# A change to a kernel

A Trainium2 kernel in raw Bass. Each change is traced through the code before it is run; then its result is given, and at the end why.

## The inputs

From the reference program:

~~~python
D_MODEL = 1024
BATCH = 1
SEQ = 256
DEPTH = 1
DEC_BATCH = 1
DEC_SEQ = 1024
PAST_LEN = 128
D_MIX = D_MODEL
POOL_WIDTH = D_MIX // 2
POOL_WINDOWS = (2, 4, 8, 16)
POOL_GROUP = POOL_WIDTH // len(POOL_WINDOWS)
MLSTM_WIDTH = D_MIX - POOL_WIDTH
MLSTM_HEADS = 4
MLSTM_HEAD_DIM = MLSTM_WIDTH // MLSTM_HEADS
CHUNK = 128
N_GATE_COLS = 4 * MLSTM_HEADS
OFF_POOL = 0
OFF_Q = OFF_POOL + POOL_WIDTH
OFF_K = OFF_Q + MLSTM_WIDTH
OFF_V = OFF_K + MLSTM_WIDTH
OFF_O = OFF_V + MLSTM_WIDTH
OFF_G = OFF_O + MLSTM_WIDTH
P_IN = OFF_G + N_GATE_COLS
N_GROUPS = 4
EXPERTS_PER_GROUP = 8
N_EXPERTS = N_GROUPS * EXPERTS_PER_GROUP
TOP_K_INNER = 2
D_EXPERT = D_MODEL // 2
MOE_BLOCK = 128
EPS = 1e-6
kernel_name = "hymba_pool_mlstm_hmoe_encoder"
_drawn_inputs = setup_inputs
def setup_inputs(seed: int = 0) -> dict:
    key = jax.random.key(seed)
    ks = jax.random.split(key, 20)
    f32 = jnp.float32
    nrm = lambda k, shape, s: jax.random.normal(k, shape, f32) * s
    H = MLSTM_HEADS
    i_bias = nrm(ks[6], (DEPTH, 2 * H), 0.1)
    f_bias = jnp.tile(jnp.linspace(3.0, 6.0, H, dtype=f32), 2)[None, :] + nrm(ks[7], (DEPTH, 2 * H), 0.1)
    return {
        "x_prompt": nrm(ks[0], (BATCH, SEQ, D_MODEL), 1.0),
        "x_sample": nrm(ks[1], (DEC_BATCH, DEC_SEQ, D_MODEL), 1.0),
        "norm1_g": 1.0 + nrm(ks[2], (DEPTH, D_MODEL), 0.05),
        "w_in": nrm(ks[3], (DEPTH, D_MODEL, P_IN), D_MODEL ** -0.5),
        "pool_w": nrm(ks[4], (DEPTH, len(POOL_WINDOWS), POOL_GROUP, POOL_GROUP), POOL_GROUP ** -0.5),
        "pool_scale": 1.0 + nrm(ks[5], (DEPTH, POOL_WIDTH), 0.1),
        "gate_b": jnp.concatenate([i_bias, f_bias], axis=-1),
        "head_norm_g": 1.0 + nrm(ks[8], (DEPTH, MLSTM_WIDTH), 0.05),
        "w_out": nrm(ks[9], (DEPTH, D_MIX, D_MODEL), D_MIX ** -0.5),
        "norm2_g": 1.0 + nrm(ks[10], (DEPTH, D_MODEL), 0.05),
        "router_group_w": nrm(ks[11], (DEPTH, D_MODEL, N_GROUPS), D_MODEL ** -0.5),
        "router_group_b": nrm(ks[12], (DEPTH, N_GROUPS), 0.01),
        "router_expert_w": nrm(ks[13], (DEPTH, D_MODEL, N_GROUPS, EXPERTS_PER_GROUP), D_MODEL ** -0.5),
        "router_expert_b": nrm(ks[14], (DEPTH, N_GROUPS, EXPERTS_PER_GROUP), 0.01),
        "expert_w_gate": nrm(ks[15], (DEPTH, N_EXPERTS, D_MODEL, D_EXPERT), D_MODEL ** -0.5),
        "expert_w_up": nrm(ks[16], (DEPTH, N_EXPERTS, D_MODEL, D_EXPERT), D_MODEL ** -0.5),
        "expert_w_down": nrm(ks[17], (DEPTH, N_EXPERTS, D_EXPERT, D_MODEL), D_EXPERT ** -0.5),
        "final_norm_g": 1.0 + nrm(ks[18], (D_MODEL,), 0.05),
    }
def setup_inputs(seed=0):
    import zlib
    import numpy as np
    out = dict(_drawn_inputs(seed))
    spreads = {}
    factors = {'router_group_b': 3.399, 'router_expert_b': 3.554}
    for name, (base, spread) in spreads.items():
        noise = np.random.default_rng([zlib.crc32(name.encode()), seed]).standard_normal(out[name].shape)
        drawn = base * np.exp(spread * noise) if base else spread * noise
        out[name] = __import__('jax').numpy.asarray(drawn.astype(out[name].dtype))
    for name, factor in factors.items():
        out[name] = (out[name] * factor).astype(out[name].dtype)
    return out
~~~

## The kernel

This version passes the check below. Parts that the changes do not touch are left out, as marked.

~~~python
from contextlib import ExitStack
import numpy as np
import concourse.bass as bass
from concourse import mybir
F32 = mybir.dt.float32
F32R = mybir.dt.float32r
BF16 = mybir.dt.bfloat16
I32 = mybir.dt.int32
ALU = mybir.AluOpType
ACT = mybir.ActivationFunctionType
AX = mybir.AxisListType
P = 128
KB = 1024
EPS = 1e-6
MASKED = -1e30
def build(nc, x_prompt, x_sample, norm1_g, w_in, pool_w, pool_scale, gate_b, head_norm_g, w_out,
          norm2_g, router_group_w, router_group_b, router_expert_w, router_expert_b,
          expert_w_gate, expert_w_up, expert_w_down, final_norm_g, y_prompt, y_sample):
    S0, D = x_prompt.shape[1:]
    S1 = x_sample.shape[1]
    T = S0 + S1
    NT = T // P
    C0 = S0 // P
    KD = D // P
    NG = pool_w.shape[1]
    WINDOWS = (2, 4, 8, 16)
    H = head_norm_g.shape[1] // P
    PW, MW = NG * P, H * P
    GR = router_group_w.shape[2]
    EPG = router_expert_w.shape[3]
    E = GR * EPG
    F = expert_w_gate.shape[3]
    KF = F // P
    NL = GR + E
    CAP = T
    SEGS = [(0, 512), (512, 512), (1024, 256)]
    assert (NT, KD, NG, H, KF, E) == (10, 8, 4, 4, 4, 32) and D == 1024
    xn2_dram = nc.dram_tensor("xn2_scratch", (T, D), F32).ap()
    y_dram = nc.dram_tensor("expert_rows", (2 * T + P, D), F32).ap()
    list_dram = nc.dram_tensor("row_lists", (E * CAP, 1), I32).ap()
    pooled_dram = nc.dram_tensor("pooledT", (PW, T), F32).ap()
    ogate_dram = nc.dram_tensor("ogateT", (MW, T), F32).ap()
    def tokens(t, a, b):
        return (a[0, t * P:(t + 1) * P, :] if t < C0 else b[0, (t - C0) * P:(t - C0 + 1) * P, :])
    base = (nc.sbuf_base + 63) // 64 * 64
    top = [base]
    def at(name, off, shape, dt):
        return nc.alloc_sbuf_tensor_at(name, shape, dt, offset=off)
    def const(name, shape, dt=F32):
        size = int(np.prod(shape[1:])) * (2 if dt == BF16 else 4)
        off = top[0]
        top[0] += (size + 31) // 32 * 32
        return at(name, off, shape, dt)
# ... lines 54 to 66 left out
    rbias = const("rbias", [P, NL])
# ... lines 68 to 79 left out
    rt = at("rt", top[0] - 4 * T, [P, 512], F32)
# ... lines 81 to 100 left out
    PADW = 8 + S0 + 8 + S1 + 8
# ... lines 102 to 114 left out
    END = V0 + 8 * KB
# ... lines 116 to 127 left out
    def cbuf(name, shape, dt=F32):
        off = c_off[0]
        c_off[0] += (int(np.prod(shape[1:])) * 4 + 31) // 32 * 32
        return at(name, off, shape, dt)
# ... lines 132 to 142 left out
    def mbuf(name, shape, dt=F32):
        off = m_off[0]
        m_off[0] += (int(np.prod(shape[1:])) * 4 + 31) // 32 * 32
        return at(name, off, shape, dt)
    NST, NRG = 12, 6
# ... lines 148 to 160 left out
    row_g = mbuf("row_g", [P, 2], I32)
# ... lines 162 to 164 left out
    NF = 6
# ... lines 166 to 168 left out
    psum = nc.alloc_psum_tensor("psum", [P, 8, 512], F32)
    def two(i):
        return psum[:, i:i + 2, :]
    ctx = ExitStack()
    with ctx:
        ctx.enter_context(nc.allow_non_contiguous_dma(reason="one word to a partition"))
        def sem(name):
            return ctx.enter_context(nc.semaphore(name))
# ... lines 177 to 191 left out
            sem(n) for n in ("kq_ready", "nm_ready", "uk_done", "wgt_done", "s_done", "kv_ready", "num_done", "state_done", "h_done"))
        wo_load = [sem(f"wo_load{i}") for i in range(2)]
        wohi_done, wolo_done = sem("wohi_done"), sem("wolo_done")
        c_in = [sem(f"c_in{i}") for i in range(2)]
        g2_in = sem("g2_in")
        xc_in = [sem(f"xc_in{i}") for i in range(2)]
        hsum_done, hss_done, hroot_done, hrecip_done, hn_done, hT_ready, mixf_done, mixhi_done, mixlo_done = (
            sem(n) for n in ("hsum_done", "hss_done", "hroot_done", "hrecip_done", "hn_done", "hT_ready", "mixf_done",
                             "mixhi_done", "mixlo_done"))
        out_ready, x1_done, x1root_done, xn2_done, xn2T_ready, xn2T_done, logits_ready = (
            sem(n) for n in ("out_ready", "x1_done", "x1root_done", "xn2_done", "xn2T_ready", "xn2T_done", "logits_ready"))
        xn2_out = [sem(f"xn2_out{i}") for i in range(2)]
        list_out = [sem(f"list_out{i}") for i in range(2)]
        chosen_done, rank_ready, slots_done, count_ready, rounds_done, wexp_done, wts_done = (
            sem(n) for n in ("chosen_done", "rank_ready", "slots_done", "count_ready", "rounds_done", "wexp_done",
                             "wts_done"))
        e_load = [sem(f"e_load{i}") for i in range(NST)]
        ehi_done, elo_done, piece_used, row_load, row_done, rows_copied, gx_load, ext_ready, exhi_done, exlo_done = (
            sem(n) for n in ("ehi_done", "elo_done", "piece_used", "row_load", "row_done", "rows_copied", "gx_load",
                             "ext_ready", "exhi_done", "exlo_done"))
        sg_done, h_ready, ht_ready, hthi_done, htlo_done, y_left, y_right, y_out, row_step = (
            sem(n) for n in ("sg_done", "h_ready", "ht_ready", "hthi_done", "htlo_done", "y_left", "y_right", "y_out",
                             "row_step"))
        f_in = [sem(f"f_in{i}") for i in range(NF)]
        f_out = [sem(f"f_out{i}") for i in range(3)]
        gf_in, f_sum, f_root, f_done = sem("gf_in"), sem("f_sum"), sem("f_root"), sem("f_done")
        pool_past = sem("pool_past")
        dve_step, act_step = sem("dve_step"), sem("act_step")
        block = ctx.enter_context(nc.Block())
        U, G, O, K, Q, VV = 0, NG, NG + 1, NG + 1 + H, NG + 1 + 2 * H, NG + 1 + 3 * H
        NSL = VV + H
        COL = {U: 0, Q: PW, K: PW + MW, VV: PW + 2 * MW, O: PW + 3 * MW}
        GATES = PW + 4 * MW
        N_EDGE = sum(w - 1 for w in WINDOWS)
        N_CONST = 20
# ... lines 227 to 232 left out
        NPROJ = len(proj)
        last_use = {m: n + 1 for n, (_, m, _) in enumerate(proj)}
        def act_results(n):
            return sum(kind in "ukq" for kind, _, _ in proj[:n])
        def bank_free(eng, n):
            if n < 4:
                return
            m = n - 4
            if m < NPROJ and proj[m][0] == "g":
                eng.wait_ge(gates_took, proj[m][2] + 1)
            elif m < NPROJ and proj[m][0] == "o":
                eng.wait_ge(ev_full, place["o", proj[m][1] - O, proj[m][2]] + 1)
            elif m < NPROJ:
                eng.wait_ge(act_took, act_results(m + 1))
            else:
                eng.wait_ge(v_took, m - NPROJ + 1)
# ... lines 249 to 255 left out
        def chunk_of(step, back):
            if not back:
                return step
            return C0 - 1 - step if step < C0 else NT - 1 - (step - C0)
        NU = 4 * NT
        def unit(n):
            step, pair, d = n // 4, n // 2 % 2, n % 2
            return step, pair, d, chunk_of(step, d)
        def complete_after(t):
            return 4 * (C0 if t < C0 else max(t, NT - 1 + C0 - t) + 1)
        order = sorted(range(NT), key=complete_after)
        EARLY = NT - 4
        def carries(step):
            return step not in (C0 - 1, NT - 1)
        def wait(eng, s, value):
            if not isinstance(value, int) or value >= 1:
                eng.wait_ge(s, value)
        def load_half_steps(eng):
            eng.wait_ge(rounds_done, 1)
            return eng.value_load(half_steps[0:1, 0:1], min_val=0, max_val=E // 2 * (NT - 1)) + E // 2
        def gu_piece(i, c):
            if isinstance(i, int) and i == 0:
                return c, c, c % NRG, 1
            return 12 * i - 4 + c, (8 + c) % NST, (2 + c) % NRG, i + c // 4
        def down_piece(i, c):
            return 12 * i + 4 + c, 4 + c, (4 + c) % NRG, i + 1
        def last_piece(i, c):
            return 12 * i + 8 + c, 8 + c, (2 + c) % NRG, i + 1
        @block.sync
        def _(sp):
# ... lines 286 to 339 left out
            def piece_in(piece, src, d2):
                number, slot, _, _ = piece
                wait(sp, elo_done, number - NST + 1)
                dst = e_st[:, slot, :, :]
                sp.dma_start(dst if d2 else dst.rearrange("p a n -> p (a n)"), src).then_inc(e_load[slot], 16)
            def gu_in(i, c):
                w = expert_w_up if c % 2 else expert_w_gate
                kk = 2 * (c // 2)
                piece_in(gu_piece(i, c), w[0, bass.ds(i % E, 1), :, :]
                         .rearrange("a (p k) n -> p (a k) n", k=KD)[:, kk:kk + 2, :], True)
            def down_in(piece, e, c):
                piece_in(piece, expert_w_down[0, bass.ds(e % E, 1), :, :]
                         .rearrange("a (p k) n -> p (a k) n", k=KF)[:, c, :], False)
            sp.wait_ge(hss_done, NT)
            for c in range(4):
                gu_in(0, c)
            sp.wait_ge(out_ready, NT)
            sp.wait_ge(x1root_done, NT)
            for c in range(4, 8):
                gu_in(0, c)
            n_half = load_half_steps(sp)
            def step(i):
                for c in range(8):
                    gu_in(i, c)
                for c in range(4):
                    down_in(down_piece(i, c), i - 1, c)
            step(1)
            with sp.Fori(1, n_half) as j:
                step(2 * j)
                step(2 * j + 1)
            last = 2 * n_half - 1
            for c in range(4):
                down_in(last_piece(last, c), last, c)
            sp.wait_ge(y_out, 32 * n_half)
            sp.dma_start(gf_b[:, :], final_norm_g.rearrange("(a d) -> a d", a=1).broadcast_to([P, D])).then_inc(gf_in, 16)
            for t in range(NT):
                if t >= NF:
# ... lines 377 to 386 left out
        def _(pool):
            def x_in_tile(t):
                if t >= 3:
                    pool.wait_ge(xn_done, t - 2)
                pool.dma_start(x_in[:, t % 3, :], tokens(t, x_prompt, x_sample)).then_inc(x_load[t % 3], 16)
# ... lines 392 to 429 left out
            pool.iota(ramp_i[:, 0:EPG], pattern=[[-1, EPG]], base=EPG, channel_multiplier=0).then_inc(pool_step, 1)
            pool.iota(ramp_i[:, EPG:EPG + E], pattern=[[CAP, E]], base=0, channel_multiplier=0).then_inc(pool_step, 1)
            pool.wait_ge(pool_step, 9)
            pool.tensor_copy(ramp[:, :], ramp_i[:, 0:EPG]).then_inc(consts_done, 1)
            pool.tensor_copy(ebase[:, :], ramp_i[:, EPG:EPG + E]).then_inc(consts_done, 1)
            pool.dma_start(list_dram.rearrange("(q n) a -> q (n a)", q=80), sentinel[:, :]).then_inc(list_set, 16)
            for i, (kind, c, s) in enumerate(ring):
                a, n = SEGS[s]
# ... lines 438 to 441 left out
            for t in order:
                pool.wait_ge(h_done, complete_after(t))
                pool.tensor_tensor(h_fb[:, 0, t, :], h_fb[:, 0, t, :], h_fb[:, 1, t, :], ALU.add).then_inc(hsum_done, 1)
            def entries_out(i):
                pool.wait_ge(slots_done, i + 1)
                for k in range(2):
                    pool.indirect_dma_start(
                        out=list_dram, out_offset=bass.IndirectOffsetOnAxis(ap=slot_i[:, i, k:k + 1], axis=0),
                        in_=rowval[:, k, order[i]:order[i] + 1], in_offset=None).then_inc(list_out[i % 2], 16)
            for i, t in enumerate(order):
                pool.wait_ge(xn2_done, i + 1)
                pool.dma_start(xn2_dram[t * P:(t + 1) * P, :], xn2[:, i % 2, :]).then_inc(xn2_out[i % 2], 16)
                if i >= 3:
                    entries_out(i - 3)
            for i in range(NT - 3, NT):
                entries_out(i)
            for i in range(2):
                pool.wait_ge(list_out[i], 16 * NT)
                pool.wait_ge(xn2_out[i], 16 * (NT // 2))
            def rows_in(i, b):
                wait(pool, rows_copied, i - 1)
                wait(pool, ext_ready, i - 1)
                pool.sem_inc(pool_past, 1)
                pool.dma_start(row_raw[:, b:b + 1],
                               list_dram[bass.ds((i % E) * CAP + (i // E) * P, P), :]).then_inc(row_load, 16)
                pool.wait_ge(row_done, i + 1)
                pool.sem_inc(pool_past, 1)
                pool.indirect_dma_start(
                    out=gx[:, b, :], out_offset=None, in_=xn2_dram,
                    in_offset=bass.IndirectOffsetOnAxis(ap=row_g[:, b:b + 1], axis=0)).then_inc(gx_load, 16)
            def rows_out(i, b):
                pool.wait_ge(y_left, i + 1)
                pool.wait_ge(y_right, i + 1)
                pool.sem_inc(pool_past, 1)
                pool.indirect_dma_start(
                    out=y_dram, out_offset=bass.IndirectOffsetOnAxis(ap=row_s[:, b:b + 1], axis=0),
                    in_=yo[:, b, :], in_offset=None).then_inc(y_out, 16)
                pool.wait_ge(y_out, 16 * (i + 1))
            rows_in(0, 0)
            rows_in(1, 1)
            rows_in(2, 0)
            n_half = load_half_steps(pool)
            with pool.Fori(1, n_half) as j:
                rows_in(2 * j + 1, 1)
                rows_out(2 * j - 2, 0)
                rows_in(2 * j + 2, 0)
                rows_out(2 * j - 1, 1)
            rows_out(2 * n_half - 2, 0)
            rows_out(2 * n_half - 1, 1)
        @block.tensor
        def _(pe):
            def product3(out, a, b, start, stop):
                (a_hi, a_lo), (b_hi, b_lo) = a, b
                pe.matmul(out, a_hi, b_hi, start=start, stop=False)
                pe.matmul(out, a_hi, b_lo, start=False, stop=False)
                return pe.matmul(out, a_lo, b_hi, start=False, stop=stop)
            def x_transposes(t):
                pe.wait_ge(xn_done, t + 1)
                if t >= 2:
                    pe.wait_ge(xlo_done, t - 1)
                for k in range(KD):
                    last = pe.transpose(psum[:, 4 + 2 * (t % 2) + k // 4, (k % 4) * P:(k % 4 + 1) * P],
                                        xn[:, t % 2, k:D:KD], ident[:, :])
                last.then_inc(xt_ready, 1)
# ... lines 506 to 607 left out
            def h_transposes(i):
                pe.wait_ge(hn_done, i + 1)
                if i >= 1:
                    pe.wait_ge(mixf_done, i)
                for k in range(H):
                    last = pe.transpose(psum[:, 4, k * P:(k + 1) * P], h_fb[:, 0, order[i], k * P:(k + 1) * P],
                                        ident[:, :])
                last.then_inc(hT_ready, 1)
            def out_rows(t, half):
                if half == 0:
                    pe.wait_ge(mixlo_done, t + 1)
                    if t >= 2:
                        pe.wait_ge(x1_done, t - 1)
                for k in range(KD):
                    c = slice(half * 512, (half + 1) * 512)
                    last = product3(psum[:, 2 * (t % 2) + half, :], (mix_hi[:, t % 2, k, :], mix_lo[:, t % 2, k, :]),
                                    (wo_hi[:, k, c], wo_lo[:, k, c]), k == 0, k == KD - 1)
                if half == 1:
                    last.then_inc(out_ready, 1)
            def xn2_transposes(t):
                pe.wait_ge(xn2_done, t + 1)
                if t >= 1:
                    pe.wait_ge(xn2T_done, t)
                for k in range(KD):
                    last = pe.transpose(psum[:, 5 + k // 4, (k % 4) * P:(k % 4 + 1) * P], xn2[:, t % 2, k:D:KD],
                                        ident[:, :])
                last.then_inc(xn2T_ready, 1)
            def router(t):
                pe.wait_ge(xn2T_done, t + 1)
                if t >= 1:
                    pe.wait_ge(slots_done, t)
                for k in range(KD):
                    last = pe.matmul(psum[:, 7, 0:NL], xn2T[:, k, :], rw[:, k, :], start=(k == 0), stop=(k == KD - 1))
                last.then_inc(logits_ready, 1)
            def ranks(t):
                pe.wait_ge(chosen_done, t + 1)
                for t2 in range(t):
                    pe.matmul(psum[:, 7, 64:64 + E], onesb[:, :], chosen[:, t2, :], start=(t2 == 0), stop=False)
                pe.matmul(psum[:, 7, 64:64 + E], laterb[:, :], chosen[:, t, :], start=(t == 0),
                          stop=True).then_inc(rank_ready, 1)
            pe.wait_ge(wolo_done, KD)
            pe.wait_ge(num_done, NU)
            pe.wait_ge(consts_done, N_CONST)
            h_transposes(0)
            h_transposes(1)
            for t in range(NT + 3):
                if 0 <= t - 3 < NT:
                    ranks(t - 3)
                if t < NT:
                    out_rows(t, 0)
                if 0 <= t - 2 < NT:
                    router(t - 2)
                if t + 2 < NT:
                    h_transposes(t + 2)
                if t < NT:
                    out_rows(t, 1)
                if 0 <= t - 1 < NT:
                    xn2_transposes(t - 1)
            pe.wait_ge(slots_done, NT)
            for t in range(NT):
                last = pe.matmul(psum[:, 7, 128:128 + E], onesb[:, :], chosen[:, t, :], start=(t == 0), stop=(t == NT - 1))
            last.then_inc(count_ready, 1)
            def ex_transposes(i, b):
                pe.wait_ge(gx_load, 16 * (i + 1))
                wait(pe, exlo_done, i)
                for k in range(KD):
                    last = pe.transpose(psum[:, 2 + k // 4, (k % 4) * P:(k % 4 + 1) * P], gx[:, b, k:D:KD], ident[:, :])
                last.then_inc(ext_ready, 1)
            def gate_up(i, b):
                pe.wait_ge(exlo_done, i + 1)
                wait(pe, h_ready, i)
                for c in range(8):
                    number, _, r, _ = gu_piece(i, c)
                    pe.wait_ge(elo_done, number + 1)
                    for kk in range(2):
                        k = 2 * (c // 2) + kk
                        last = product3(psum[:, c % 2, :], (ex_hi[:, b, k, :], ex_lo[:, b, k, :]),
                                        (e_hi[:, r, kk, :], e_lo[:, r, kk, :]), k == 0, k == KD - 1)
                    last.then_inc(piece_used, 1)
            def down(piece, i):
                pe.wait_ge(htlo_done, i + 1)
                wait(pe, y_left, i)
                wait(pe, y_right, i)
                for c in range(4):
                    number, _, r, _ = piece(c)
                    pe.wait_ge(elo_done, number + 1)
                    for half in range(2):
                        last = product3(psum[:, 4 + half, :], (ht_hi[:, c, :], ht_lo[:, c, :]),
                                        (e_hi[:, r, half, :], e_lo[:, r, half, :]), c == 0, c == 3)
                    last.then_inc(piece_used, 1)
            def h_turn(i):
                pe.wait_ge(h_ready, i + 1)
                for k in range(KF):
                    last = pe.transpose(psum[:, 6, k * P:(k + 1) * P], hh[:, k:F:KF], ident[:, :])
                last.then_inc(ht_ready, 1)
            def step(i, b):
                gate_up(i, b)
                ex_transposes(i + 1, 1 - b)
                down(lambda c: down_piece(i, c), i - 1)
                h_turn(i)
# ... lines 708 to 719 left out
        def _(act):
            steps = [0]
            def link(ins):
                steps[0] += 1
                ins.then_inc(act_step, 1)
                act.wait_ge(act_step, steps[0])
            def w_part(m):
                act.wait_ge(w_load[m % 2], 16 * (m // 2 + 1 + (3 if m >= G and m % 2 == G % 2 else 0)))
                if m >= 4:
                    act.wait_ge(proj_ready, last_use[m - 4])
                act.activation(w_hi[:, m % 4, :, :], w_st[:, m % 2, :, :], ACT.Copy).then_inc(whi_done, 1)
            def x_part(t):
                act.wait_ge(xt_ready, t + 1)
                b = 4 + 2 * (t % 2)
                for half in range(2):
                    ins = act.activation(xT_hi[:, 4 * half:4 * half + 4, t * P:(t + 1) * P],
                                         psum[:, b + half, :].rearrange("p (k n) -> p k n", k=4), ACT.Copy)
                ins.then_inc(xhi_done, 1)
            def ring_slot(i):
                if i >= 4:
                    act.wait_ge(ev_out[i % 4], 16 * (i // 4))
# ... lines 741 to 816 left out
            def head_squares(i):
                t = order[i]
                act.wait_ge(hsum_done, i + 1)
                for h in range(H):
                    ins = act.activation(h_fb[:, 1, t, h * P:(h + 1) * P], h_fb[:, 0, t, h * P:(h + 1) * P],
                                         ACT.Square, accum_out=hstat[:, 0, i, h:h + 1])
                ins.then_inc(hss_done, 1)
# ... lines 824 to 850 left out
            def head_roots(first, stop):
                act.wait_ge(hss_done, stop)
                act.activation(hstat[:, 1, first:stop, :], hstat[:, 0, first:stop, :], ACT.Sqrt, bias=epsc[:, :],
                               scale=1.0 / P).then_inc(hroot_done, 1)
            def norm_heads(i):
                if i in (0, squared):
                    act.wait_ge(hrecip_done, 1 if i == 0 else 2)
                t = order[i]
                for h in range(H):
                    ins = act.activation(h_fb[:, 0, t, h * P:(h + 1) * P], h_fb[:, 0, t, h * P:(h + 1) * P], ACT.Copy,
                                         scale=hstat[:, 1, i, h:h + 1])
                ins.then_inc(hn_done, 1)
            def mix_hi_part(i):
                act.wait_ge(mixf_done, i + 1)
                if i >= 2:
                    act.wait_ge(out_ready, i - 1)
                act.activation(mix_hi[:, i % 2, :, :], mixf[:, i % 2, :, :], ACT.Copy).then_inc(mixhi_done, 1)
            def second_root(i):
                act.wait_ge(x1_done, i + 1)
                if i >= 1:
                    act.wait_ge(x1root_done, i)
                link(act.activation(sq_c[:, :], x1[:, order[i], :], ACT.Square, accum_out=stat[:, 2, i:i + 1]))
                act.activation(stat[:, 3, i:i + 1], stat[:, 2, i:i + 1], ACT.Sqrt, bias=epsc[:, :],
                               scale=1.0 / D).then_inc(x1root_done, 1)
            def xn2T_part(i):
                act.wait_ge(xn2T_ready, i + 1)
                if i >= 1:
                    act.wait_ge(logits_ready, i)
                for half in range(2):
                    ins = act.activation(xn2T[:, 4 * half:4 * half + 4, :],
                                         psum[:, 5 + half, :].rearrange("p (k n) -> p k n", k=4), ACT.Copy)
                ins.then_inc(xn2T_done, 1)
# ... lines 883 to 904 left out
            def hi_part(piece):
                number, slot, r, loads = piece
                act.wait_ge(e_load[slot], 16 * loads)
                wait(act, piece_used, number - NRG + 1)
                act.activation(e_hi[:, r, :, :], e_st[:, slot, :, :], ACT.Copy).then_inc(ehi_done, 1)
            def ex_hi_part(i, b):
                act.wait_ge(ext_ready, i + 1)
                for half in range(2):
                    ins = act.activation(ex_hi[:, b, 4 * half:4 * half + 4, :],
                                         psum[:, 2 + half, :].rearrange("p (k n) -> p k n", k=4), ACT.Copy)
                ins.then_inc(exhi_done, 1)
            def ht_hi_part(i):
                act.wait_ge(ht_ready, i + 1)
                act.activation(ht_hi[:, :, :], psum[:, 6, :].rearrange("p (k n) -> p k n", k=KF),
                               ACT.Copy).then_inc(hthi_done, 1)
            def y_half(i, b, whole):
                act.wait_ge(piece_used, whole)
                act.activation(yo[:, b, 0:512], psum[:, 4, :], ACT.Copy).then_inc(y_left, 1)
            def silu(i):
                act.wait_ge(piece_used, gu_piece(i, 7)[0] + 1)
                wait(act, h_ready, i)
                act.activation(sg[:, :], psum[:, 0, :], ACT.Silu).then_inc(sg_done, 1)
            def step(i, b):
                for c in range(2):
                    hi_part(gu_piece(i, c))
                ht_hi_part(i - 1)
                hi_part(gu_piece(i, 2))
                if not isinstance(i, int) or i >= 2:
                    y_half(i - 2, b, down_piece(i - 1, 3)[0] + 1)
                for c in range(3, 8):
                    hi_part(gu_piece(i, c))
                for c in range(2):
                    hi_part(down_piece(i, c))
                silu(i)
                ex_hi_part(i + 1, 1 - b)
                for c in range(2, 4):
                    hi_part(down_piece(i, c))
# ... lines 942 to 968 left out
        def _(dve):
            steps = [0]
            def link(ins):
                steps[0] += 1
                ins.then_inc(dve_step, 1)
                dve.wait_ge(dve_step, steps[0])
            def w_part(m):
                dve.wait_ge(whi_done, m + 1)
                dve.tensor_tensor(w_lo[:, m % 4, :, :], w_st[:, m % 2, :, :], w_hi[:, m % 4, :, :].bitcast(F32),
                                  ALU.subtract).then_inc(wlo_done, 1)
                if m == G - 2:
                    dve.wait_ge(wlo_done, m + 1)
                    dve.memset(w_st[:, G % 2, :, :], 0.0).then_inc(gate_slot_zero, 1)
            def x_part(t):
                dve.wait_ge(xhi_done, t + 1)
                b = 4 + 2 * (t % 2)
                for half in range(2):
                    k = slice(4 * half, 4 * half + 4)
                    ins = dve.tensor_tensor(xT_lo[:, k, t * P:(t + 1) * P],
                                            psum[:, b + half, :].rearrange("p (k n) -> p k n", k=4),
                                            xT_hi[:, k, t * P:(t + 1) * P].bitcast(F32), ALU.subtract)
                ins.then_inc(xlo_done, 1)
# ... lines 991 to 1029 left out
            def by_direction(fn):
                fn(slice(0, 32), slice(0, T), slice(0, T))
                ins = None
                for a, b in ((0, S0), (S0, T)):
                    rev = slice(b - 1, a - 1 if a else None, -1)
                    ins = fn(slice(32, 64), slice(a, b), rev)
                return ins
            def turn(dst, src):
                return by_direction(lambda r, o, i: dve.tensor_copy(dst[r, o], src[r, i]))
            def ends(x):
                return x[:, :].rearrange("p (c n) -> p c n", n=P)[:, :, P - 1]
            def starts(x):
                return x[:, :].rearrange("p (c n) -> p c n", n=P)[:, :, 0]
            def per_chunk(x):
                return x[:, :].unsqueeze(2).broadcast_to([64, NT, P])
            def chunked(x):
                return x[:, :].rearrange("p (c n) -> p c n", n=P)
            def gates_in(s, n):
                a, length = SEGS[s]
                dve.wait_ge(proj_ready, n + 1)
                if s == 0:
                    dve.wait_ge(consts_in, 16 * 11)
                dve.tensor_scalar(g_i[:, a:a + length], psum[0:64, n % 4, 0:length], gbias[:, 0:1], None, ALU.add)
                dve.tensor_scalar(g_f[:, a:a + length], psum[64:P, n % 4, 0:length], gbias[:, 1:2], None,
                                  ALU.add).then_inc(gates_took, 1)
# ... lines 1055 to 1107 left out
            def pair_of(x):
                return x[:, 0:2 * (P + 1)].rearrange("p (h n) -> p h n", h=2)
            def weighted(n):
                step, pair, d, ck = unit(n)
                dve.wait_ge(wgt_done, n + 1)
                if n >= 2:
                    dve.wait_ge(kv_ready, n - 1)
                dve.tensor_tensor(sT[:, d, :, :], psum[:, 4 * d, 2 * P:4 * P].rearrange("p (h n) -> p h n", h=2),
                                  wgt[:, d, :, :], ALU.mult).then_inc(s_done, 1)
            def heads_out(n):
# ... lines 1118 to 1128 left out
                ins.then_inc(state_done, 1)
                wait(dve, h_done, n - 1)
                link(dve.tensor_tensor(tq[:, d, :, :], pair_of(psum[:, 4 * d + 3, :]),
                                       cols[:, ck, 1, r:r + 2].unsqueeze(2).broadcast_to([P, 2, P + 1]), ALU.mult))
                dve.tensor_tensor(tq[:, d, :, :], tq[:, d, :, :], pair_of(psum[:, 4 * d + 2, :]), ALU.add).then_inc(num_done, 1)
                dve.wait_ge(num_done, n + 1)
                link(dve.tensor_tensor(dn[:, d, :], tq[:, d, :, P], cols[:, ck, 2, r:r + 2], ALU.max))
# ... lines 1136 to 1152 left out
            def mix(i):
                b = i % 2
                dve.wait_ge(c_in[b], 32 * (i // 2 + 1))
                dve.wait_ge(hT_ready, i + 1)
                for k in range(H):
                    ins = dve.scalar_tensor_tensor(out=mixf[:, b, NG + k, :], in0=psum[:, 4, k * P:(k + 1) * P],
                                                   scalar=hgain[:, k:k + 1], in1=og[:, b, k, :],
                                                   op0=ALU.mult, op1=ALU.mult)
                ins.then_inc(mixf_done, 1)
            def mix_lo_part(i):
                b = i % 2
                dve.wait_ge(mixhi_done, i + 1)
                dve.tensor_tensor(mix_lo[:, b, :, :], mixf[:, b, :, :], mix_hi[:, b, :, :].bitcast(F32),
                                  ALU.subtract).then_inc(mixlo_done, 1)
            def residual(i):
                b, t = i % 2, order[i]
                dve.wait_ge(out_ready, i + 1)
                dve.wait_ge(xc_in[b], 16 * (i // 2 + 1))
                x1_t = x1[:, t, :].rearrange("p (a n) -> p a n", a=2)
                dve.tensor_tensor(x1_t, x1_t, two(2 * b), ALU.add).then_inc(x1_done, 1)
            def second_norm(i):
                b, t = i % 2, order[i]
                dve.wait_ge(x1root_done, i + 1)
                link(dve.reciprocal(stat[:, 3, i:i + 1], stat[:, 3, i:i + 1]))
                if i >= 2:
                    dve.wait_ge(xn2_out[b], 16 * (i // 2))
                    dve.wait_ge(xn2T_ready, i - 1)
                if i == 0:
                    dve.wait_ge(g2_in, 16)
                dve.scalar_tensor_tensor(out=xn2[:, b, :], in0=x1[:, t, :], scalar=stat[:, 3, i:i + 1],
                                         in1=g2_b[:, :], op0=ALU.mult, op1=ALU.mult).then_inc(xn2_done, 1)
            lg, el = rt[:, 16:16 + GR], rt[:, 16 + GR:16 + NL]
            gtop, gr, etop, er, etop2 = (rt[:, 52 + i:53 + i] for i in range(5))
# ... lines 1186 to 1189 left out
            def first_max(values, n, top, key, one_hot):
                link(dve.tensor_reduce(top, values, AX.X, ALU.max))
                link(dve.scalar_tensor_tensor(out=eq[:, 0:n], in0=values, scalar=top, in1=ramp[:, EPG - n:EPG],
                                              op0=ALU.is_ge, op1=ALU.mult))
                link(dve.tensor_reduce(key, eq[:, 0:n], AX.X, ALU.max))
                link(dve.tensor_scalar(one_hot, ramp[:, EPG - n:EPG], key, None, ALU.is_equal))
            def route(t):
                dve.wait_ge(logits_ready, t + 1)
                wait(dve, chosen_done, t)
                link(dve.tensor_tensor(rt[:, 16:16 + NL], psum[:, 7, 0:NL], rbias[:, :], ALU.add))
                first_max(lg, GR, gtop, gr, oh_g)
                dve.tensor_scalar(rgs[:, order[t], :], lg, gtop, None, ALU.subtract)
                by_group = emask.rearrange("p (g e) -> p g e", g=GR)
                link(dve.tensor_tensor(by_group, el.rearrange("p (g e) -> p g e", g=GR),
                                       oh_g.unsqueeze(2).broadcast_to([P, GR, EPG]), ALU.mult))
                link(dve.tensor_reduce(esel, emask.rearrange("p (g e) -> p e g", g=GR), AX.X, ALU.add))
                first_max(esel, EPG, etop, er, oh_e[:, 0:EPG])
                link(dve.scalar_tensor_tensor(out=esel2, in0=oh_e[:, 0:EPG], scalar=MASKED, in1=esel,
                                              op0=ALU.mult, op1=ALU.add))
                first_max(esel2, EPG, etop2, er, oh_e[:, EPG:2 * EPG])
                dve.tensor_tensor(rd21[:, order[t]:order[t] + 1], etop2, etop, ALU.subtract)
                for k in range(2):
                    ins = dve.tensor_tensor(both[:, k * E:(k + 1) * E].rearrange("p (g e) -> p g e", g=GR),
                                            oh_g.unsqueeze(2).broadcast_to([P, GR, EPG]),
                                            oh_e[:, k * EPG:(k + 1) * EPG].unsqueeze(1).broadcast_to([P, GR, EPG]),
                                            ALU.mult)
                link(ins)
                dve.tensor_tensor(chosen[:, t, :], both[:, 0:E], both[:, E:2 * E], ALU.add).then_inc(chosen_done, 1)
            def list_rows(t):
                dve.wait_ge(rank_ready, t + 1)
                wait(dve, slots_done, t)
                link(dve.tensor_tensor(rank, psum[:, 7, 64:64 + E], ebase[:, :], ALU.add))
                link(dve.tensor_tensor(prod.rearrange("p (k e) -> p k e", k=2), both.rearrange("p (k e) -> p k e", k=2),
                                       rank.unsqueeze(1).broadcast_to([P, 2, E]), ALU.mult))
                link(dve.tensor_reduce(slot_f, prod.rearrange("p (k e) -> p k e", k=2), AX.X, ALU.add))
                dve.tensor_copy(slot_i[:, t, :], slot_f).then_inc(slots_done, 1)
            def head_reciprocal(part, first, stop):
                dve.wait_ge(hroot_done, part)
                dve.reciprocal(hstat[:, 1, first:stop, :], hstat[:, 1, first:stop, :]).then_inc(hrecip_done, 1)
# ... lines 1229 to 1258 left out
            link(dve.tensor_tensor(wts[:, 1, :], wts[:, 0, :], rd21[:, :], ALU.mult))
            def lo_part(piece):
                number, slot, r, _ = piece
                dve.wait_ge(ehi_done, number + 1)
                dve.tensor_tensor(e_lo[:, r, :, :], e_st[:, slot, :, :], e_hi[:, r, :, :].bitcast(F32),
                                  ALU.subtract).then_inc(elo_done, 1)
            def ex_lo_part(i, b):
                dve.wait_ge(exhi_done, i + 1)
                for half in range(2):
                    k = slice(4 * half, 4 * half + 4)
                    ins = dve.tensor_tensor(ex_lo[:, b, k, :], psum[:, 2 + half, :].rearrange("p (k n) -> p k n", k=4),
                                            ex_hi[:, b, k, :].bitcast(F32), ALU.subtract)
                ins.then_inc(exlo_done, 1)
            def ht_lo_part(i):
                dve.wait_ge(hthi_done, i + 1)
                dve.tensor_tensor(ht_lo[:, :, :], psum[:, 6, :].rearrange("p (k n) -> p k n", k=KF),
                                  ht_hi[:, :, :].bitcast(F32), ALU.subtract).then_inc(htlo_done, 1)
            def source_rows(i, b):
                dve.wait_ge(row_load, 16 * (i + 1))
                wait(dve, gx_load, 16 * (i - 1))
                wait(dve, row_done, i)
                dve.tensor_copy(row_f[:, 0:1], row_raw[:, b:b + 1]).then_inc(row_step, 1)
                dve.wait_ge(row_step, 3 * i + 1)
                dve.tensor_scalar(row_f[:, 1:2], row_f[:, 0:1], float(T), float(T), ALU.is_ge, ALU.mult).then_inc(row_step, 1)
                dve.wait_ge(row_step, 3 * i + 2)
                dve.tensor_tensor(row_f[:, 2:3], row_f[:, 0:1], row_f[:, 1:2], ALU.subtract).then_inc(row_step, 1)
                dve.wait_ge(row_step, 3 * i + 3)
                dve.tensor_scalar(row_g[:, b:b + 1], row_f[:, 2:3], float(T - 1), None, ALU.min).then_inc(row_done, 1)
            def keep_rows(i, b):
                wait(dve, y_out, 16 * (i - 1))
                dve.tensor_copy(row_s[:, b:b + 1], row_raw[:, b:b + 1]).then_inc(rows_copied, 1)
            def y_half(i, b, whole):
                dve.wait_ge(piece_used, whole)
                dve.tensor_copy(yo[:, b, 512:1024], psum[:, 5, :]).then_inc(y_right, 1)
            def hidden(i):
                dve.wait_ge(sg_done, i + 1)
                wait(dve, ht_ready, i)
                dve.tensor_tensor(hh[:, :], psum[:, 1, :], sg[:, :], ALU.mult).then_inc(h_ready, 1)
            def step(i, b):
                for c in range(2):
                    lo_part(gu_piece(i, c))
                ht_lo_part(i - 1)
                source_rows(i + 1, 1 - b)
                lo_part(gu_piece(i, 2))
                if not isinstance(i, int) or i >= 2:
                    y_half(i - 2, b, down_piece(i - 1, 3)[0] + 1)
                for c in range(3, 8):
                    lo_part(gu_piece(i, c))
                for c in range(2):
                    lo_part(down_piece(i, c))
                hidden(i)
                ex_lo_part(i + 1, 1 - b)
                for c in range(2, 4):
                    lo_part(down_piece(i, c))
                keep_rows(i, b)
            for c in range(4):
                lo_part(gu_piece(0, c))
            source_rows(0, 0)
            ex_lo_part(0, 0)
            source_rows(1, 1)
            for c in range(4, 8):
                lo_part(gu_piece(0, c))
            hidden(0)
            ex_lo_part(1, 1)
            keep_rows(0, 0)
            step(1, 1)
            n_half = load_half_steps(dve)
            with dve.Fori(1, n_half) as j:
                step(2 * j, 0)
# ... lines 1328 to 1334 left out
            def final_sum(t):
                b = t % NF
                dve.wait_ge(f_in[b], 32 * (t // NF + 1))
                link(dve.scalar_tensor_tensor(out=x1[:, t, :], in0=f_y[:, b, 0, :], scalar=wts[:, 0, t:t + 1],
                                              in1=x1[:, t, :], op0=ALU.mult, op1=ALU.add))
                dve.scalar_tensor_tensor(out=x1[:, t, :], in0=f_y[:, b, 1, :], scalar=wts[:, 1, t:t + 1],
                                         in1=x1[:, t, :], op0=ALU.mult, op1=ALU.add).then_inc(f_sum, 1)
            def final_norm(t):
                dve.wait_ge(f_root, t + 1)
                link(dve.reciprocal(wts[:, 3, t:t + 1], wts[:, 3, t:t + 1]))
                if t == 0:
                    dve.wait_ge(gf_in, 16)
                if t >= 3:
                    dve.wait_ge(f_out[t % 3], 16 * (t // 3))
                dve.scalar_tensor_tensor(out=f_o[:, t % 3, :], in0=x1[:, t, :], scalar=wts[:, 3, t:t + 1],
                                         in1=gf_b[:, :], op0=ALU.mult, op1=ALU.mult).then_inc(f_done, 1)
# ... lines 1351 to 1355 left out
_INS = ["x_prompt", "x_sample", "norm1_g", "w_in", "pool_w", "pool_scale", "gate_b", "head_norm_g", "w_out",
        "norm2_g", "router_group_w", "router_group_b", "router_expert_w", "router_expert_b",
        "expert_w_gate", "expert_w_up", "expert_w_down", "final_norm_g"]
def kernel(**inputs):
# ... lines 1360 to 1365 left out
    for name in _INS:
        a = _np.ascontiguousarray(inputs[name])
        arrays[f"in_{name}_dram"] = a
        args.append(nc.dram_tensor(f"in_{name}_dram", a.shape, _mybir.dt.from_np(a.dtype), kind="ExternalInput").ap())
    for i, name in enumerate(("x_prompt", "x_sample")):
        args.append(nc.dram_tensor(f"out_{i}_dram", inputs[name].shape, _mybir.dt.float32, kind="ExternalOutput").ap())
# ... lines 1372 to 1375 left out
~~~

## The check

Each version is built for the chip and then run in the instruction-level simulator with its race detector on. The run must end, and the outputs must be finite and agree with the reference within bounds. A version can fail by a data race, a semaphore race, a deadlock, NaN or inf, wrong values, a read of memory that it has not written, or a refusal by the build. The simulator fills memory that was never written with NaN and refuses most reads of bytes that still belong to an earlier tile. The race detector takes semaphore waits and drains, with what follows from them, as order. Queue order serves between TensorE's matmuls and transposes, except in the row-tile case below; on another engine it does not order a compute instruction's write after an earlier compute instruction's read, whatever the distance. It also counts as data races, when nothing orders them, two engines on one PSUM bank and 32-partition quadrant, reads included; two matmuls from different row tiles of one tiling mode into one bank and quadrant; and two Pool instructions in which different Q7 cores both read or both write the same 16 partitions, the cores being counted from each operand's start partition. A wait on an engine's compute instruction covers its earlier compute instructions. Most reads of SBUF or PSUM bytes last written under another tensor's name are refused, padding included.

## Change 1, to the kernel above

~~~diff
--- before.py
+++ after.py
@@ -198,8 +198,9 @@
         hsum_done, hss_done, hroot_done, hrecip_done, hn_done, hT_ready, mixf_done, mixhi_done, mixlo_done = (
             sem(n) for n in ("hsum_done", "hss_done", "hroot_done", "hrecip_done", "hn_done", "hT_ready", "mixf_done",
                              "mixhi_done", "mixlo_done"))
-        out_ready, x1_done, x1root_done, xn2_done, xn2T_ready, xn2T_done, logits_ready = (
-            sem(n) for n in ("out_ready", "x1_done", "x1root_done", "xn2_done", "xn2T_ready", "xn2T_done", "logits_ready"))
+        out_ready, x1_done, x1root_done, xn2_done, xn2T_ready, xn2T_done, logits_ready, logits_taken = (
+            sem(n) for n in ("out_ready", "x1_done", "x1root_done", "xn2_done", "xn2T_ready", "xn2T_done", "logits_ready",
+                             "logits_taken"))
         xn2_out = [sem(f"xn2_out{i}") for i in range(2)]
         list_out = [sem(f"list_out{i}") for i in range(2)]
         chosen_done, rank_ready, slots_done, count_ready, rounds_done, wexp_done, wts_done = (
@@ -357,13 +358,13 @@
             sp.wait_ge(x1root_done, NT)
             for c in range(4, 8):
                 gu_in(0, c)
-            n_half = load_half_steps(sp)
             def step(i):
                 for c in range(8):
                     gu_in(i, c)
                 for c in range(4):
                     down_in(down_piece(i, c), i - 1, c)
             step(1)
+            n_half = load_half_steps(sp)
             with sp.Fori(1, n_half) as j:
                 step(2 * j)
                 step(2 * j + 1)
@@ -458,12 +459,13 @@
             for i in range(2):
                 pool.wait_ge(list_out[i], 16 * NT)
                 pool.wait_ge(xn2_out[i], 16 * (NT // 2))
-            def rows_in(i, b):
+            def list_in(i, b):
                 wait(pool, rows_copied, i - 1)
                 wait(pool, ext_ready, i - 1)
                 pool.sem_inc(pool_past, 1)
                 pool.dma_start(row_raw[:, b:b + 1],
                                list_dram[bass.ds((i % E) * CAP + (i // E) * P, P), :]).then_inc(row_load, 16)
+            def rows_in(i, b):
                 pool.wait_ge(row_done, i + 1)
                 pool.sem_inc(pool_past, 1)
                 pool.indirect_dma_start(
@@ -477,13 +479,18 @@
                     out=y_dram, out_offset=bass.IndirectOffsetOnAxis(ap=row_s[:, b:b + 1], axis=0),
                     in_=yo[:, b, :], in_offset=None).then_inc(y_out, 16)
                 pool.wait_ge(y_out, 16 * (i + 1))
+            list_in(0, 0)
+            list_in(1, 1)
             rows_in(0, 0)
             rows_in(1, 1)
+            list_in(2, 0)
             rows_in(2, 0)
             n_half = load_half_steps(pool)
             with pool.Fori(1, n_half) as j:
+                list_in(2 * j + 1, 1)
                 rows_in(2 * j + 1, 1)
                 rows_out(2 * j - 2, 0)
+                list_in(2 * j + 2, 0)
                 rows_in(2 * j + 2, 0)
                 rows_out(2 * j - 1, 1)
             rows_out(2 * n_half - 2, 0)
@@ -632,10 +639,12 @@
                     last = pe.transpose(psum[:, 5 + k // 4, (k % 4) * P:(k % 4 + 1) * P], xn2[:, t % 2, k:D:KD],
                                         ident[:, :])
                 last.then_inc(xn2T_ready, 1)
-            def router(t):
+            def router(t, ranks_read):
                 pe.wait_ge(xn2T_done, t + 1)
                 if t >= 1:
-                    pe.wait_ge(slots_done, t)
+                    pe.wait_ge(logits_taken, t)
+                if ranks_read:
+                    pe.wait_ge(slots_done, ranks_read)
                 for k in range(KD):
                     last = pe.matmul(psum[:, 7, 0:NL], xn2T[:, k, :], rw[:, k, :], start=(k == 0), stop=(k == KD - 1))
                 last.then_inc(logits_ready, 1)
@@ -651,12 +660,15 @@
             h_transposes(0)
             h_transposes(1)
             for t in range(NT + 3):
-                if 0 <= t - 3 < NT:
+                if 0 <= t - 3 < NT and t != NT + 1:
                     ranks(t - 3)
                 if t < NT:
                     out_rows(t, 0)
-                if 0 <= t - 2 < NT:
-                    router(t - 2)
+                if t == NT + 1:
+                    router(t - 2, t - 3)
+                    ranks(t - 3)
+                elif 0 <= t - 2 < NT:
+                    router(t - 2, t - 2)
                 if t + 2 < NT:
                     h_transposes(t + 2)
                 if t < NT:
@@ -1196,7 +1208,8 @@
             def route(t):
                 dve.wait_ge(logits_ready, t + 1)
                 wait(dve, chosen_done, t)
-                link(dve.tensor_tensor(rt[:, 16:16 + NL], psum[:, 7, 0:NL], rbias[:, :], ALU.add))
+                dve.tensor_tensor(rt[:, 16:16 + NL], psum[:, 7, 0:NL], rbias[:, :], ALU.add).then_inc(logits_taken, 1)
+                dve.wait_ge(logits_taken, t + 1)
                 first_max(lg, GR, gtop, gr, oh_g)
                 dve.tensor_scalar(rgs[:, order[t], :], lg, gtop, None, ALU.subtract)
                 by_group = emask.rearrange("p (g e) -> p g e", g=GR)
@@ -1311,11 +1324,13 @@
                 for c in range(2, 4):
                     lo_part(down_piece(i, c))
                 keep_rows(i, b)
-            for c in range(4):
+            for c in range(2):
                 lo_part(gu_piece(0, c))
             source_rows(0, 0)
+            source_rows(1, 1)
+            for c in range(2, 4):
+                lo_part(gu_piece(0, c))
             ex_lo_part(0, 0)
-            source_rows(1, 1)
             for c in range(4, 8):
                 lo_part(gu_piece(0, c))
             hidden(0)
~~~

### Trace

1. The hunks, in order.
 - Semaphores: `logits_taken` is added.
 - SP: `load_half_steps(sp)` moves from before `step(1)` to after it; it concerns `rounds_done`, `e_st` and `e_load`.
 - Pool: `rows_in` is split into `list_in` (`row_raw`, `row_load`) and `rows_in` (`row_done`, `gx`, `gx_load`).
 - Pool calls: the prologue becomes list 0, list 1, rows 0, rows 1, list 2, rows 2; in the loop each list stays next to its rows.
 - PE `router`: it waits on `logits_taken`, and on `slots_done` by argument (bank 7).
 - PE loop: at t = 11, `router(9, 8)` comes before `ranks(8)`.
 - DVE `route`: the first add increments `logits_taken` instead of being a `link`.
 - DVE prologue: `source_rows(1, 1)` moves ahead of `ex_lo_part(0, 0)`.

2. `logits_taken`. Only `route(t)` increments it, once per t, and waits `t + 1` on the same engine. The values are 1 to 10. PE waits `logits_taken >= t`, so there is one producer in order. `link` counts its steps in Python, so dropping one link shifts the increments and waits of `dve_step` together. The printed semaphore names come to about 90, and the Trainium skill gives 256; the names in the hidden lines cannot be counted exactly.

3. SP. `step(1)` loads pieces 8 to 19. Pieces 8 to 11 give `elo_done` values of -3 to 0, so they issue without a wait, into slots 8 to 11. Piece 12 waits `elo_done >= 1`, and piece 19 waits for 8. Could this lock? The values 1 to 8 come from `lo_part(gu_piece(0, c))` on DVE, whose pieces 0 to 7 SP has already loaded, so there is no cycle there. Could slots 8 to 11 overlay a buffer that routing still uses, now that `rounds_done` no longer precedes them? The offsets of `e_st` and the routing buffers are in left-out lines; this cannot be decided from the print. The bounds themselves are read later, as DVE already does after its `step(1, 1)`.

4. PE trips. At t = 2, `router(0, 0)` waits only `xn2T_done >= 1`. At t = 6, `router(4, 4)` waits `logits_taken >= 4` and `slots_done >= 4`, no weaker than before. At t = 10, `ranks(7)` precedes `router(8, 8)`. At t = 11, `router(9, 8)` waits `xn2T_done >= 10`, `logits_taken >= 9` and `slots_done >= 8`, then `ranks(8)` waits `chosen_done >= 9`. At t = 12, `ranks(9)` runs. Every index runs once.

5. Is bank 7 safe at t = 11? The DVE reads of it are the first add of `route` and the `rank` add of `list_rows`. Before `router(9)` writes, `logits_taken >= 9` covers the add of `route(8)`, and `slots_done >= 8` covers `list_rows(7)`. `list_rows(8)` waits `rank_ready >= 9`, which follows `router(9)` in the PE stream. Could `route(9)` read the logits while `ranks(8)` writes? The DVE driver loop is left out, but `both` is a single buffer that `route(9)` overwrites and `list_rows(8)` reads, so `list_rows(8)` must come first, and its wait on `rank_ready` puts `ranks(8)` before that read. The router group has stopped before the `start` of `ranks(8)` clears bits, and clearing bits keeps data, so columns 0 to 35 survive.

6. Does the swap lock? `router(9)` needs `xn2T_part(9)`, hence `logits_ready >= 9` from t = 10 and the transposes of t = 10. PE already passed `xn2_transposes(9)` before t = 11 in the old order. Nothing printed makes ACT wait there on `ranks(8)`.

7. Pool prologue, by hand. `list_in(0, 0)`: `wait(pool, rows_copied, -1)` and `wait(pool, ext_ready, -1)` emit nothing. The DMA into `row_raw[:, 0:1]` issues with `.then_inc(row_load, 16)`. `list_in(1, 1)`: both values are 0, so again nothing is emitted. `pool.sem_inc(pool_past, 1)` waits for no DMA. The second DMA issues, into `row_raw[:, 1:2]`, also with `.then_inc(row_load, 16)`.

8. Which increment meets the first wait? `source_rows(0, 0)` on DVE does `dve.wait_ge(row_load, 16 * (i + 1))`, that is 16. With both transfers in flight, the 16 can be made from transfer 0, transfer 1 or a mixture. The Trainium skill's DMA page says that a DMA's engines finish independently, that completion is not FIFO per issuing engine, and that two DMAs in flight on one semaphore let an early wait pass before the first has landed. Being on one Pool queue therefore closes nothing.

9. Did the old text have a closing line? Yes: the old `rows_in(0, 0)` went on to `pool.wait_ge(row_done, i + 1)` before `rows_in(1, 1)` issued its list load, and `row_done` 1 follows the DVE wait on `row_load >= 16`. That wait is now in the split-off `rows_in`, called after both lists. The ambiguity is present on every schedule, since neither issue has a wait between.

10. The same question for `gx_load`. `rows_in(0, 0)` waits `row_done >= 1` and issues the gather of `gx[:, 0, :]` with +16. `rows_in(1, 1)` waits `row_done >= 2` and issues the gather of `gx[:, 1, :]`, also +16. Formerly `row_done` 2 came after `ex_lo_part(0, 0)`, which waits `exhi_done >= 1`, hence `ext_ready`, hence PE's `gx_load >= 16`. Now `source_rows(1, 1)` sits before it, and its own `wait(dve, gx_load, 16 * (i - 1))` has value 0. So the second gather can start while the first is in flight, and `ex_transposes(0)` waiting for 16 can be met by either: a second instance.

11. Remaining trips. `list_in(2, 0)` waits `rows_copied >= 1` and `ext_ready >= 1`. The former follows `source_rows(1)` and its wait of `row_load >= 32`, which is the total of two, so order is restored there. In the loop, `list_in(3, 1)` is issued directly before `rows_in(3, 1)` and after `rows_in(2, 0)` has waited `row_done >= 3`; this is the old order. `row_f` is guarded by `wait(dve, row_done, i)`, and `row_step` runs 1 to 3, then 4 to 6.

12. Weighing. The bank 7 swap holds by the lines in step 5. The overlay of step 3 is undecided. The certain fault is at `row_load`: a wait for 16 with two unordered +16 sources, followed by the like at `gx_load`. Its consequence would also be an unordered read of `row_raw[:, 0:1]` by DVE, but the root and the first thing expected to be reported is the wait that different increments can meet. The forecast is a semaphore race.

Verdict before the run: it fails with a semaphore race (chance of passing: 6 in 100).

### Result

The version failed with a semaphore race.

~~~text
SemaphoreRace: DVE (I-7837) waits for semaphore $203 row_load >= 16, which can be met by Pool (I-832) (incremented it to 16) and also by Pool (I-834) (incremented it to 32): on hardware the wait may pass after either.
~~~

## Trying a fix

Steps 8 and 9 found it: the wait `row_load >= 16` (I-7837) is that of `source_rows(0, 0)`; I-832 and I-834 are the two list loads, counting to 16 and 32. Each buffer needs its own count. Step 10's twin on `gx_load` needs the same.

~~~diff
--- before.py
+++ after.py
@@ -208,6 +208,8 @@
                              "wts_done"))
         e_load = [sem(f"e_load{i}") for i in range(NST)]
-        ehi_done, elo_done, piece_used, row_load, row_done, rows_copied, gx_load, ext_ready, exhi_done, exlo_done = (
-            sem(n) for n in ("ehi_done", "elo_done", "piece_used", "row_load", "row_done", "rows_copied", "gx_load",
+        row_load = [sem(f"row_load{i}") for i in range(2)]
+        gx_load = [sem(f"gx_load{i}") for i in range(2)]
+        ehi_done, elo_done, piece_used, row_done, rows_copied, ext_ready, exhi_done, exlo_done = (
+            sem(n) for n in ("ehi_done", "elo_done", "piece_used", "row_done", "rows_copied",
                              "ext_ready", "exhi_done", "exlo_done"))
         sg_done, h_ready, ht_ready, hthi_done, htlo_done, y_left, y_right, y_out, row_step = (
@@ -465,5 +467,5 @@
                 pool.sem_inc(pool_past, 1)
                 pool.dma_start(row_raw[:, b:b + 1],
-                               list_dram[bass.ds((i % E) * CAP + (i // E) * P, P), :]).then_inc(row_load, 16)
+                               list_dram[bass.ds((i % E) * CAP + (i // E) * P, P), :]).then_inc(row_load[b], 16)
             def rows_in(i, b):
                 pool.wait_ge(row_done, i + 1)
@@ -471,5 +473,5 @@
                 pool.indirect_dma_start(
                     out=gx[:, b, :], out_offset=None, in_=xn2_dram,
-                    in_offset=bass.IndirectOffsetOnAxis(ap=row_g[:, b:b + 1], axis=0)).then_inc(gx_load, 16)
+                    in_offset=bass.IndirectOffsetOnAxis(ap=row_g[:, b:b + 1], axis=0)).then_inc(gx_load[b], 16)
             def rows_out(i, b):
                 pool.wait_ge(y_left, i + 1)
@@ -681,5 +683,5 @@
             last.then_inc(count_ready, 1)
             def ex_transposes(i, b):
-                pe.wait_ge(gx_load, 16 * (i + 1))
+                pe.wait_ge(gx_load[b], 8 * (i - b) + 16)
                 wait(pe, exlo_done, i)
                 for k in range(KD):
@@ -1288,6 +1290,6 @@
                                   ht_hi[:, :, :].bitcast(F32), ALU.subtract).then_inc(htlo_done, 1)
             def source_rows(i, b):
-                dve.wait_ge(row_load, 16 * (i + 1))
-                wait(dve, gx_load, 16 * (i - 1))
+                dve.wait_ge(row_load[b], 8 * (i - b) + 16)
+                wait(dve, gx_load[b], 8 * (i - b))
                 wait(dve, row_done, i)
                 dve.tensor_copy(row_f[:, 0:1], row_raw[:, b:b + 1]).then_inc(row_step, 1)
~~~

With i = 2m + b, each buffer's wait asks for 16(m + 1), and its next DMA is issued only after that count was waited for, so no second source remains. The reuse wait becomes 16m, covering gather i - 2. Two semaphores are added. Risks are a left-out use of the old names, left-out callers' values of `b`, and the undecided `e_st` overlay of step 3. A pass is more likely than not. Chance of passing: 77 in 100.

The patched version passed the check.

The run confirms that a count per buffer removes the reported ambiguity; the patched version was not run on a chip. It cures the fault: both list loads and both gathers may still be in flight together, and nothing of the change is given up. The `gx_load` half was never reported or run alone, so it is supported by the code, not proven by a message. The forecast's risks about left-out callers and `e_st` did not show.

## Why change 1 failed

Before the change, the wait on `row_done` inside the old `rows_in(0, 0)` kept the second list load behind the wait for the first. For the gathers, `ex_lo_part(0, 0)` ahead of `source_rows(1, 1)` did the same.

A chip could be harmed: the same page reports stale partitions from two DMAs sharing one semaphore. Here that would mean wrong row indices (not run).

The trace in hindsight. The forecast was right. Steps 7 to 9 decided it: no guard is emitted for the first two lists, and the old closing line, `pool.wait_ge(row_done, i + 1)`, now comes after both. The second fault of step 10, on `gx_load`, is real by the code though no message shows it; the patched version removes it with `gx_load[b]`. Step 3 left open whether slots 8 to 11 overlay a routing buffer, and step 5 inferred the order of `list_rows(8)` and `route(9)` from `both`, the DVE loop being left out. The patched version keeps both changes and passed, so the check found no fault in either.

To carry over. When a load is split from the step that consumed it so that two such loads are issued together, check each wait on their shared semaphore that counts only some of the increments. The others must be ordered after that wait, or after the increments it counts. If they are not, restore that order, wait for the sum where that serves, or give each slot in flight its own semaphore.
